# A change to a kernel

A Trainium2 kernel in Tile for eight cores. Each change is traced through the code before it is run; then its result is given, and at the end why.

## The inputs

From the reference program:

~~~python
D_MODEL = 1024
BATCH = 1
SEQ = 512
DEPTH = 1
LRU_HEADS = 8
LRU_BLOCK = D_MODEL // 8
D_LRU = LRU_HEADS * LRU_BLOCK
CONV_GROUPS = 4
D_CONV = CONV_GROUPS * (D_MODEL // 8)
D_MIX = D_LRU + D_CONV
D_IN = 2 * D_LRU + 3 * D_CONV
IN_SPLITS = (D_LRU, 2 * D_LRU, 2 * D_LRU + D_CONV, 2 * D_LRU + 2 * D_CONV)
LRU_CONV_W = 4
LRU_PADS = ((LRU_CONV_W - 1, 0), (0, LRU_CONV_W - 1))
LRU_C = 8.0
SHORT_CONV_W = 3
PEER_HEADS = 8
PEER_QDIM = 256
PEER_HALF = PEER_QDIM // 2
N_KEYS = 128
N_EXPERTS = N_KEYS * N_KEYS
PEER_TOPK = 16
PEER_CHUNK = 128
LN_EPS = 1e-5
RMS_EPS = 1e-6
ALPHA = (2.0 * DEPTH) ** 0.25
BETA = (8.0 * DEPTH) ** -0.25
kernel_name = "hymba_griffin_shortconv_peer_encoder_block"
_drawn_inputs = setup_float32
def setup_float32(seed: int = 0) -> dict:
    key = jax.random.key(0)
    ks = jax.random.split(key, 28)
    f32 = jnp.float32
    L = DEPTH
    def nrm(k, shape, scale):
        return jax.random.normal(k, shape, f32) * scale
    a0 = jax.random.uniform(ks[10], (L, 2, D_LRU), f32, minval=0.9, maxval=0.999)
    p = a0 ** (1.0 / LRU_C)
    lam = jnp.log(p) - jnp.log1p(-p)
    return {
        "x": nrm(ks[0], (BATCH, SEQ, D_MODEL), 1.0),
        "ln_emb_g": 1.0 + nrm(ks[1], (D_MODEL,), 0.02),
        "ln_emb_b": nrm(ks[2], (D_MODEL,), 0.02),
        "w_in": nrm(ks[3], (L, D_MODEL, D_IN), D_MODEL ** -0.5),
        "lru_conv_w": nrm(ks[4], (L, 2, LRU_CONV_W, D_LRU), LRU_CONV_W ** -0.5),
        "lru_conv_b": nrm(ks[5], (L, 2, D_LRU), 0.01),
        "lru_wa": nrm(ks[6], (L, 2, LRU_HEADS, LRU_BLOCK, LRU_BLOCK), LRU_BLOCK ** -0.5),
        "lru_ba": nrm(ks[7], (L, 2, D_LRU), 0.01),
        "lru_wx": nrm(ks[8], (L, 2, LRU_HEADS, LRU_BLOCK, LRU_BLOCK), LRU_BLOCK ** -0.5),
        "lru_bx": nrm(ks[9], (L, 2, D_LRU), 0.01),
        "lru_lambda": lam,
        "conv_w": nrm(ks[11], (L, SHORT_CONV_W, D_CONV), SHORT_CONV_W ** -0.5),
        "norm_lru_g": 1.0 + nrm(ks[12], (L, D_LRU), 0.02),
        "norm_conv_g": 1.0 + nrm(ks[13], (L, D_CONV), 0.02),
        "w_out": nrm(ks[14], (L, D_MIX, D_MODEL), BETA * D_MIX ** -0.5),
        "ln1_g": 1.0 + nrm(ks[15], (L, D_MODEL), 0.02),
        "ln1_b": nrm(ks[16], (L, D_MODEL), 0.02),
        "peer_wq": nrm(ks[17], (L, D_MODEL, PEER_HEADS * PEER_QDIM), D_MODEL ** -0.5),
        "peer_k1": nrm(ks[18], (L, N_KEYS, PEER_HALF), PEER_HALF ** -0.5),
        "peer_k2": nrm(ks[19], (L, N_KEYS, PEER_HALF), PEER_HALF ** -0.5),
        "peer_u": nrm(ks[20], (L, N_EXPERTS, D_MODEL), D_MODEL ** -0.5),
        "peer_v": nrm(ks[21], (L, N_EXPERTS, D_MODEL), BETA),
        "ln2_g": 1.0 + nrm(ks[22], (L, D_MODEL), 0.02),
        "ln2_b": nrm(ks[23], (L, D_MODEL), 0.02),
    }
def setup_float32(seed=0):
    import zlib
    import numpy as np
    out = dict(_drawn_inputs(seed))
    spreads = {}
    factors = {'lru_ba': 20.279, 'lru_bx': 6.741, 'norm_conv_g': 2.694, 'ln2_g': 7.967, 'ln2_b': 8.217}
    for name, (base, spread) in spreads.items():
        noise = np.random.default_rng([zlib.crc32(name.encode()), seed]).standard_normal(out[name].shape)
        drawn = base * np.exp(spread * noise) if base else spread * noise
        out[name] = __import__('jax').numpy.asarray(drawn.astype(out[name].dtype))
    for name, factor in factors.items():
        out[name] = (out[name] * factor).astype(out[name].dtype)
    return out
def setup_inputs():
    return {k: jnp.asarray(v).astype(jnp.bfloat16) for k, v in setup_float32(0).items()}
~~~

## The kernel

This version passes the check below.

~~~python
from contextlib import ExitStack
import concourse.bass as bass
import concourse.tile as tile
from concourse import mybir
from concourse.masks import make_identity
AF = mybir.ActivationFunctionType
ALU = mybir.AluOpType
AX = mybir.AxisListType
F32 = mybir.dt.float32
BF = mybir.dt.bfloat16
I32 = mybir.dt.int32
FH = mybir.dt.float16
U32 = mybir.dt.uint32
ALPHA = 2.0 ** 0.25
GROUPS = [list(range(8))]
C8 = ("core_a", "core_b", "hbm")
NEG = -3.0e38
def input_shard_spec():
    return {
        "lru_wa": (None, None, C8, None, None),
        "lru_wx": (None, None, C8, None, None),
        "lru_conv_w": (None, None, None, C8),
        "lru_conv_b": (None, None, C8),
        "lru_ba": (None, None, C8),
        "lru_bx": (None, None, C8),
        "lru_lambda": (None, None, C8),
        "conv_w": (None, None, C8),
        "norm_lru_g": (None, C8),
        "norm_conv_g": (None, C8),
        "peer_u": (None, C8, None),
        "peer_v": (None, C8, None),
    }
def kernel(tc, ins, outs):
    nc = tc.nc
    out = outs[0]
    V, A, P, T = nc.vector, nc.scalar, nc.gpsimd, nc.tensor
    pid = nc.sync.partition_id()
    D = nc.sync.dma_start
    es = ExitStack()
    es.enter_context(tc.manual_schedule())
    P0 = es.enter_context(tc.sbuf_pool(name="p0", bufs=1))
    PS = es.enter_context(tc.psum_pool(name="ps", bufs=2))
    def mm(name):
        return PS.tile([128, 512], F32, name=name, tag="mm", bufs=4)
    def sm(name):
        return PS.tile([128, 512], F32, name=name, tag="sm", bufs=2)
    def tp(name, dt=BF):
        return PS.tile([128, 1024], dt, name=name, tag="tp", bufs=2)
    identf = P0.tile([128, 128], F32, name="identf")
    identb = P0.tile([128, 128], BF, name="identb")
    onesf = P0.tile([128, 128], F32, name="onesf")
    onesb = P0.tile([128, 1], BF, name="onesb")
    identh = P0.tile([128, 128], FH, name="identh")
    sel64 = P0.tile([128, 64], BF, name="sel64")
    f64 = P0.tile([128, 64], F32, name="f64")
    f32_ = P0.tile([128, 32], F32, name="f32")
    f16 = P0.tile([128, 16], F32, name="f16")
    pair2 = P0.tile([128, 2, 64], F32, name="pair2")
    pair4 = P0.tile([128, 4, 32], F32, name="pair4")
    sel32 = P0.tile([128, 32], BF, name="sel32")
    iotaI = P0.tile([128, 128], I32, name="iotaI")
    iota16 = P0.tile([128, 16], BF, name="iota16")
    hmask = P0.tile([128, 2], BF, name="hmask")
    yr = P0.tile([128, 8, 64], FH, name="yr")
    ycr = P0.tile([64, 8, 64], FH, name="ycr")
    str_ = P0.tile([128, 8, 2], F32, name="str")
    H1T = P0.tile([128, 8, 8, 64], FH, name="H1T")
    UT = P0.tile([128, 16, 8, 128], BF, name="UT")
    h1 = P0.tile([128, 512], F32, name="h1")
    hT = P0.tile([128, 8, 64], FH, name="hT")
    h1c = P0.tile([128, 4, 256], F32, name="h1c")
    g2 = P0.tile([128, 256], BF, name="g2")
    b2 = P0.tile([128, 256], BF, name="b2")
    kk = P0.tile([128, 2, 128], BF, name="kk")
    kT = P0.tile([128, 2, 128], BF, name="kT")
    rq = es.enter_context(tc.sbuf_pool(name="wqp", bufs=1, side="right"))
    wq = rq.tile([128, 8, 2048], BF, name="wq")
    wqf = wq[:].rearrange("p a c -> p (a c)")
    rs = ExitStack()
    W = rs.enter_context(tc.sbuf_pool(name="wp", bufs=1, side="right"))
    g1 = W.tile([128, 512], BF, name="g1")
    b1 = W.tile([128, 512], BF, name="b1")
    wol = W.tile([128, 8, 1024], BF, name="wol")
    woc = W.tile([64, 8, 1024], BF, name="woc")
    hres = W.tile([128, 512], F32, name="hres")
    e1 = ExitStack()
    E = e1.enter_context(tc.sbuf_pool(name="early", bufs=1))
    make_identity(nc, identf[:])
    V.tensor_copy(identb[:], identf[:])
    zt = P0.tile([128, 512], BF, name="zt")
    V.memset(zt[:], 0.0)
    VG = E.tile([16, 128], BF, name="VG")
    VR = E.tile([21, 128], BF, name="VR")
    xt = E.tile([128, 4, 1024], BF, name="xt")
    win = E.tile([128, 8, 448], BF, name="win")
    wiv = ins["w_in"][0].rearrange("(a p) c -> p a c", p=128)
    def x_load(i):
        D(out=xt[:, i, :], in_=ins["x"][0, i * 128:(i + 1) * 128, :])
    V.memset(VR[:], 0.0)
    vrl = [
        (VR[0:8, :], ins["lru_conv_w"][0].rearrange("d k c -> (d k) c")),
        (VR[8:10, :], ins["lru_conv_b"][0]),
        (VR[14:16, :], ins["lru_lambda"][0]),
        (VR[10:12, :], ins["lru_ba"][0]),
        (VR[12:14, :], ins["lru_bx"][0]),
        (VR[16:17, :], ins["norm_lru_g"][:, :]),
        (VR[17:20, 0:64], ins["conv_w"][0]),
        (VR[20:21, 0:64], ins["norm_conv_g"][:, :]),
    ]
    for o, i_ in vrl:
        nc.gpsimd.dma_start(out=o, in_=i_)
    D(out=VG[0:8, :], in_=ins["ln_emb_g"][:].rearrange("(r c) -> r c", r=8))
    x_load(0)
    D(out=VG[8:16, :], in_=ins["ln_emb_b"][:].rearrange("(r c) -> r c", r=8))
    for i in range(1, 4):
        x_load(i)
    D(out=win[:, :, 0:128], in_=wiv[:, :, bass.ds(pid * 128, 128)])
    wa = E.tile([128, 2, 128], BF, name="wa")
    wx = E.tile([128, 2, 128], BF, name="wx")
    D(out=wa[:], in_=ins["lru_wa"][0].rearrange("d h i j -> i (d h) j"))
    for n, off in enumerate((2560, 3072)):
        D(out=win[:, :, 256 + n * 64:320 + n * 64], in_=wiv[:, :, bass.ds(pid * 64 + off, 64)])
    D(out=wx[:], in_=ins["lru_wx"][0].rearrange("d h i j -> i (d h) j"))
    D(out=win[:, :, 128:256], in_=wiv[:, :, bass.ds(pid * 128 + 1024, 128)])
    D(out=win[:, :, 384:448], in_=wiv[:, :, bass.ds(pid * 64 + 2048, 64)])
    def bcast(t, ap, q):
        n = 1024 // q
        D(out=t[:], in_=ap.rearrange("(q c) -> q c", q=q).unsqueeze(1).to_broadcast([q, 128 // q, n]))
    un = [UT[:, j].rearrange("p a b -> p (a b)") for j in range(16)]
    def u_load(j):
        D(out=un[j], in_=ins["peer_u"][0, j * 128:(j + 1) * 128, :])
    def u_tile(j, eng):
        ps = tp("ups")
        for dt in range(8):
            T.transpose(ps[:, dt * 128:(dt + 1) * 128], un[j][:, dt * 128:(dt + 1) * 128], identb[:])
        src = ps[:].rearrange("p (a b) -> p a b", a=8)
        if eng is A:
            A.copy(UT[:, j, :, :], src)
        else:
            V.tensor_copy(UT[:, j, :, :], src)
    xo = E.tile([128, 512], BF, name="xo")
    g0 = E.tile([128, 512], BF, name="g0")
    b0 = E.tile([128, 512], BF, name="b0")
    for n in range(2):
        D(out=xo[n * 64:(n + 1) * 64, :], in_=ins["x"][0, bass.ds(pid * 64, 64), n * 512:(n + 1) * 512])
    bcast(g0, ins["ln_emb_g"][:], 2)
    bcast(b0, ins["ln_emb_b"][:], 2)
    for j in range(4):
        u_load(j)
    D(out=kk[:, 0, :], in_=ins["peer_k1"][0])
    D(out=kk[:, 1, :], in_=ins["peer_k2"][0])
    D(out=woc[:], in_=ins["w_out"][0, 1024:1536, :].rearrange("(r p) d -> p r d", p=64))
    for n in range(2):
        D(out=wol[:, n * 4:(n + 1) * 4, :],
          in_=ins["w_out"][0, n * 512:(n + 1) * 512, :].rearrange("(r p) d -> p r d", p=128))
    wqv = ins["peer_wq"][0].rearrange("(a p) c -> p a c", p=128)
    def q_cols(t, dt, n):
        return t[:, dt, :].rearrange("p (g n c) -> p g n c", g=2, n=2)[:, :, n, :]
    def q_load(dt, n):
        D(out=q_cols(wq[:], dt, n), in_=q_cols(wqv, dt, n))
    V.memset(onesf[:], 1.0)
    V.memset(onesb[:], 1.0)
    P.iota(iotaI[:], [[1, 128]], base=0, channel_multiplier=0)
    P.iota(iota16[:], [[1, 16]], base=0, channel_multiplier=0, allow_small_or_imprecise_dtypes=True)
    P.memset(h1c[:], 0.0)
    eps = P0.tile([128, 2], F32, name="eps")
    V.memset(eps[:, 0:1], 1e-5)
    V.memset(eps[:, 1:2], 1e-6)
    warm = P0.tile([128, 2], F32, name="warm")
    V.memset(warm[:], 1.0)
    A.activation(warm[:, 0:1], warm[:, 1:2], AF.Sqrt)
    V.tensor_tensor(f64[:], identf[:, 0:64], identf[:, 64:128], ALU.add)
    V.tensor_tensor(f32_[:], f64[:, 0:32], f64[:, 32:64], ALU.add)
    V.tensor_tensor(f16[:], f32_[:, 0:16], f32_[:, 16:32], ALU.add)
    V.tensor_copy(sel64[:], f64[:])
    V.tensor_copy(identh[:], identf[:])
    V.memset(sel32[:], 0.0)
    V.tensor_copy(sel32[:, 0:16], f16[:])
    V.tensor_scalar(pair2[:], f64[:].unsqueeze(1).to_broadcast([128, 2, 64]), 0.5, None, ALU.mult)
    V.tensor_scalar(pair4[:], f32_[:].unsqueeze(1).to_broadcast([128, 4, 32]), 0.25, None, ALU.mult)
    V.memset(hmask[:], 0.0)
    V.memset(hmask[0:64, 0:1], 1.0)
    V.memset(hmask[64:128, 1:2], 1.0)
    def ln_moments(pool, src, name):
        st = pool.tile([128, 6], F32, name=name + "s")
        V.bn_stats(st[:], src)
        m = pool.tile([128, 2], F32, name=name + "m")
        V.bn_aggr(m[:], st[:])
        V.scalar_tensor_tensor(m[:, 1:2], m[:, 0:1], m[:, 0:1], m[:, 1:2], ALU.mult, ALU.add)
        return m
    def ln_var(pool, m, pair, name):
        ps = sm(name + "p")
        T.matmul(ps[:, 0:2], pair[:].rearrange("p a b -> p (a b)"), m[:], start=True, stop=True)
        r = pool.tile([128, 4], F32, name=name + "r")
        V.tensor_copy(r[:, 0:2], ps[:, 0:2])
        V.scalar_tensor_tensor(r[:, 2:3], r[:, 0:1], r[:, 0:1], r[:, 1:2], ALU.mult, ALU.subtract)
        A.activation(r[:, 2:3], r[:, 2:3], AF.Sqrt, scale=-1.0, bias=eps[:, 0:1])
        return r
    def ln_rstd(r):
        V.reciprocal(r[:, 3:4], r[:, 2:3])
        return r[:, 0:1], r[:, 3:4]
    def ln_finish(pool, m, pair, name):
        return ln_rstd(ln_var(pool, m, pair, name))
    def ln_stats(pool, src, pair, name):
        return ln_finish(pool, ln_moments(pool, src, name), pair, name)
    def busy(n):
        ps = sm("busy")
        for _ in range(n):
            T.matmul(ps[:], identb[:], zt[:], start=True, stop=True)
    ones2 = E.tile([5, 128], BF, name="ones2")
    V.memset(ones2[:], 0.0)
    V.memset(ones2[0:2, :], 1.0)
    GB = E.tile([128, 8, 5], BF, name="GB")
    gb16 = E.tile([128, 8], BF, name="gb16")
    V.memset(GB[:], 0.0)
    wg = E.tile([128, 8, 448], BF, name="wg")
    def wscale(c0, n):
        P.tensor_tensor(wg[:, :, c0:c0 + n], win[:, :, c0:c0 + n],
                        gb16[:].unsqueeze(2).to_broadcast([128, 8, n]), ALU.mult)
    mv = E.tile([128, 4, 2], F32, name="mv")
    xT = E.tile([128, 8, 512], BF, name="xT")
    busy(5)
    for i in range(4):
        ps = tp("xps")
        for dt in range(8):
            T.transpose(ps[:, dt * 128:(dt + 1) * 128], xt[:, i, dt * 128:(dt + 1) * 128], identb[:])
        A.copy(xT[:, :, i * 128:(i + 1) * 128], ps[:].rearrange("p (a b) -> p a b", a=8))
        st = E.tile([128, 2, 6], F32, name="st", bufs=2)
        for s in range(2):
            V.bn_stats(st[:, s, :], xt[:, i, s * 512:(s + 1) * 512])
        V.bn_aggr(mv[:, i, :], st[:])
        if i == 0:
            vps = PS.tile([128, 1024], BF, name="vps", tag="sm", bufs=2)
            T.transpose(vps[:, 0:16], VG[:], identb[0:16, 0:16])
            V.tensor_scalar(GB[:, :, 2], vps[:, 0:8], -1.0, None, ALU.mult)
            V.tensor_scalar(GB[:, :, 3], vps[:, 0:8], -1.0, None, ALU.mult)
            V.tensor_copy(GB[:, :, 4], vps[:, 8:16])
            V.tensor_copy(gb16[:], vps[:, 0:8])
        if i == 1:
            busy(1)
    wscale(0, 128)
    wscale(256, 128)
    vps2 = PS.tile([128, 1024], BF, name="vps2", tag="sm", bufs=2)
    T.transpose(vps2[:, 0:21], VR[:], identb[0:21, 0:21])
    std = E.tile([128, 4], F32, name="std")
    A.activation(std[:], mv[:, :, 1], AF.Sqrt, bias=eps[:, 0:1])
    VC = E.tile([128, 21], F32, name="VC")
    hb = E.tile([128, 4], F32, name="hb")
    dw = E.tile([128, 8, 128], BF, name="dw")
    dwc = E.tile([64, 3, 64], BF, name="dwc")
    def col(i, n=128):
        return VC[0:n, i:i + 1]
    def dwk(k0, k1):
        for k in range(k0, k1):
            V.tensor_scalar(dw[:, k, :], identb[:], col(k), None, ALU.mult)
    st5 = E.tile([128, 4, 5], BF, name="st5")
    V.tensor_copy(VC[:], vps2[:, 0:21])
    V.tensor_copy(st5[:, :, 2], mv[:, :, 0])
    V.tensor_tensor(st5[:, :, 3], mv[:, :, 0], st5[:, :, 2], ALU.subtract)
    rstd = E.tile([128, 4], F32, name="rstd")
    V.reciprocal(rstd[:], std[:])
    V.tensor_copy(st5[:, :, 0], rstd[:])
    V.tensor_copy(st5[:, :, 4], std[:])
    V.tensor_tensor(st5[:, :, 1], rstd[:], st5[:, :, 0], ALU.subtract)
    dwk(0, 2)
    CB = E.tile([5, 448], BF, name="CB")
    rowsb = E.tile([5, 512], BF, name="rowsb")
    Rb = E.tile([128, 512], F32, name="Rb")
    def cproj(c0, n):
        ps = sm("cps")
        for dt in range(8):
            T.matmul(ps[0:5, 0:n], GB[:, dt, :], win[:, dt, c0:c0 + n], start=dt == 0, stop=dt == 7)
        return ps
    def cstore(ps, c0, n):
        A.copy(CB[:, c0:c0 + n], ps[0:5, 0:n])
    def zmore(ps, c0, n, d0, d1=8):
        for dt in range(d0, d1):
            T.matmul(ps[0:n, :], wg[:, dt, c0:c0 + n], xT[:, dt, :], start=dt == 0, stop=False)
    def zbegin(c0, n, name, d1=8):
        ps = mm(name)
        zmore(ps, c0, n, 0, d1)
        return ps
    def zend(ps, c0, n):
        T.matmul(ps[0:n, :], CB[:, c0:c0 + n], rowsb[:], start=False, stop=True)
        return ps
    cstore(cproj(0, 128), 0, 128)
    cps = cproj(256, 128)
    zx = zbegin(0, 128, "zx", 5)
    rps = tp("rps")
    for i in range(4):
        T.transpose(rps[0:5, i * 128:(i + 1) * 128], st5[:, i, :], identb[:])
    zmore(zx, 0, 128, 5)
    V.tensor_copy(rowsb[:], rps[0:5, 0:512])
    cstore(cps, 256, 128)
    spl = E.tile([128, 2], F32, name="spl")
    A.activation(spl[:], VC[:, 14:16], AF.Softplus, scale=-1.0)
    c4 = E.tile([128, 2], F32, name="c4")
    Rps = mm("Rps")
    T.matmul(Rps[:], ones2[:], rowsb[:], start=True, stop=True)
    zend(zx, 0, 128)
    A.copy(Rb[:], Rps[:])
    cpg = cproj(128, 128)
    cpb = cproj(384, 64)
    A.activation(warm[:, 0:1], warm[:, 1:2], AF.Exp)
    dwk(2, 4)
    V.tensor_scalar(hb[:], VC[:, 10:14], 0.5, None, ALU.mult)
    col1 = tc.collective(replica_groups=GROUPS, shared_outs=[yr[:], ycr[:], str_[:], H1T[:]], sems=4)
    cc = col1.__enter__()
    sy, sc_, sst, sh = cc.sems
    xrp = E.tile([128, 518], FH, name="xrp")
    P.memset(xrp[:, 0:3], 0.0)
    P.memset(xrp[:, 515:518], 0.0)
    V.tensor_tensor(xrp[:, 3:515], zx[:], Rb[:], ALU.mult)
    dwk(4, 8)
    V.tensor_copy(CB[:, 128:256], cpg[0:5, 0:128])
    V.tensor_copy(CB[:, 384:448], cpb[0:5, 0:64])
    V.tensor_scalar(c4[:], spl[:], -4.0, None, ALU.mult)
    R2 = E.tile([64, 512], F32, name="R2")
    wscale(128, 128)
    wscale(384, 64)
    P.tensor_tensor(R2[:], Rb[0:64, :], Rb[0:64, :], ALU.mult)
    for k in range(3):
        P.tensor_scalar(dwc[:, k, :], identb[0:64, 0:64], col(17 + k, 64), None, ALU.mult)
    pp = E.tile([64, 514], FH, name="pp")[:]
    P.memset(pp[:, 0:1], 0.0)
    P.memset(pp[:, 513:514], 0.0)
    xc = E.tile([128, 2, 512], FH, name="xc")
    pcv = []
    for d in range(2):
        ps = mm("cv")
        for k in range(4):
            o = k + 3 * d
            T.matmul(ps[:], dw[:, d * 4 + k, :], xrp[:, o:o + 512], start=k == 0, stop=k == 3)
        pcv.append(ps)
    A.activation(xc[:, 0, :], pcv[0][:], AF.Identity, bias=col(8))
    V.tensor_scalar(xc[:, 1, :], pcv[1][:], col(9), None, ALU.add)
    xtf = xt[:].rearrange("p a b -> p (a b)")
    th = xtf[:, 0:2048].bitcast(F32).rearrange("p (k t) -> p k t", k=2)
    uu = xtf[:, 2048:3072].bitcast(FH).rearrange("p (k t) -> p k t", k=2)
    ah = xtf[:, 3072:4096].bitcast(FH).rearrange("p (k t) -> p k t", k=2)
    aa = E.tile([128, 2, 512], F32, name="aa")
    a2 = E.tile([128, 2, 512], F32, name="a2")
    hh = E.tile([128, 2, 512], FH, name="hh")
    cxs = E.tile([64, 512], F32, name="cxs")
    pri = []
    for w_, n in ((wa, "r"), (wx, "i")):
        for d in range(2):
            ps = mm("r" + n)
            T.matmul(ps[:], w_[:, d, :], xc[:, d, :], start=True, stop=True)
            pri.append(ps)
    for d in range(2):
        A.activation(th[:, d, :], pri[d][:], AF.Tanh, scale=0.5, bias=hb[:, d:d + 1])
        A.activation(aa[:, d, :], th[:, d, :], AF.Exp, scale=c4[:, d:d + 1], bias=c4[:, d:d + 1])
        V.scalar_tensor_tensor(a2[:, d, :], aa[:, d, :], -0.25, aa[:, d, :], ALU.mult, ALU.mult)
        V.tensor_scalar(a2[:, d, :], a2[:, d, :], 0.25, 1e-30, ALU.add, ALU.max)
    for d in range(2):
        A.activation(uu[:, d, :], pri[2 + d][:], AF.Tanh, scale=0.5, bias=hb[:, 2 + d:3 + d])
        V.scalar_tensor_tensor(uu[:, d, :], uu[:, d, :], 1.0, xc[:, d, :], ALU.add, ALU.mult)
    zcx = zend(zbegin(256, 128, "zcx"), 256, 128)
    zg_ = zend(zbegin(128, 128, "zg"), 128, 128)
    zcb = zend(zbegin(384, 64, "zcb"), 384, 64)
    zg = E.tile([128, 512], F32, name="zg")
    gl = E.tile([128, 512], FH, name="gl")
    zcs = E.tile([64, 512], F32, name="zcs")
    A.copy(cxs[:], zcx[64:128, :])
    A.activation(warm[:, 0:1], warm[:, 1:2], AF.Sqrt)
    for d in range(2):
        A.activation(ah[:, d, :], a2[:, d, :], AF.Sqrt)
    V.tensor_tensor(cxs[:], zcx[0:64, :], cxs[:], ALU.mult)
    P.tensor_tensor(pp[:, 1:513], cxs[:], R2[:], ALU.mult)
    A.copy(zg[:], zg_[:])
    P.tensor_tensor(zg[:], zg[:], Rb[:], ALU.mult)
    A.activation(warm[:, 0:1], warm[:, 1:2], AF.Gelu_apprx_tanh)
    A.activation(gl[:], zg[:], AF.Gelu_apprx_tanh)
    A.copy(zcs[:], zcb[0:64, :])
    P.tensor_tensor(zcs[:], zcs[:], Rb[0:64, :], ALU.mult)
    u_tile(0, A)
    kps = tp("kps")
    for i in range(2):
        T.transpose(kps[:, i * 128:(i + 1) * 128], kk[:, i, :], identb[:])
    A.copy(kT[:], kps[:, 0:256].rearrange("p (a b) -> p a b", a=2))
    pcc = mm("pcc")
    for k in range(3):
        T.matmul(pcc[0:64, :], dwc[:, k, :], pp[:, k:k + 512], start=k == 0, stop=k == 2)
    busy(2)
    V.tensor_tensor(uu[:, 0, :], uu[:, 0, :], ah[:, 0, :], ALU.mult)
    V.tensor_tensor_scan(hh[:, 0, :], aa[:, 0, :], uu[:, 0, :], 0.0, ALU.mult, ALU.add)
    V.tensor_tensor(uu[:, 1, :], uu[:, 1, :], ah[:, 1, :], ALU.mult)
    V.tensor_tensor_scan(hh[:, 1, ::-1], aa[:, 1, ::-1], uu[:, 1, ::-1], 0.0, ALU.mult, ALU.add)
    ycs = E.tile([64, 8, 64], FH, name="ycs")
    ycq = E.tile([64, 512], BF, name="ycq")
    yl = E.tile([128, 512], FH, name="yl")
    yc = E.tile([64, 512], FH, name="yc")
    ys = E.tile([128, 8, 64], FH, name="ys")
    ysq = E.tile([128, 512], BF, name="ysq")
    V.tensor_tensor(yl[:], hh[:, 0, :], hh[:, 1, :], ALU.add)
    V.tensor_tensor(yl[:], yl[:], gl[:], ALU.mult)
    V.tensor_scalar(ys[:].rearrange("p a b -> p (a b)"), yl[:], col(16), None, ALU.mult)
    inc_y = cc.remote_dma_broadcast_einops(yr[:], ys[:], remote_sem=sy, rearrange="R p S f -> S p R f")
    A.activation(ysq[:], yl[:], AF.Square)
    V.tensor_tensor(yc[:], pcc[0:64, :], zcs[:], ALU.mult)
    V.tensor_scalar(ycs[:].rearrange("p a b -> p (a b)"), yc[:], col(20, 64), None, ALU.mult)
    inc_c = cc.remote_dma_broadcast_einops(ycr[:], ycs[:], remote_sem=sc_, rearrange="R p S f -> S p R f")
    sps = sm("sps")
    for n in range(2):
        o = sps[n * 64:(n + 1) * 64, :]
        for j in range(8):
            T.matmul(o[:, 2 * j:2 * j + 1], ysq[:, j * 64:(j + 1) * 64], onesb[:], start=True, stop=True)
    A.activation(ycq[:], yc[:], AF.Square)
    A.activation(warm[:, 0:1], warm[:, 1:2], AF.Sqrt)
    busy(2)
    for n in range(2):
        o = sps[n * 64:(n + 1) * 64, :]
        for j in range(8):
            T.matmul(o[:, 2 * j + 1:2 * j + 2], ycq[:, j * 64:(j + 1) * 64], onesb[0:64, :], start=True, stop=True)
    sts = E.tile([128, 8, 2], F32, name="sts")
    V.tensor_copy(sts[:], sps[:, 0:16].rearrange("p (a b) -> p a b", a=8))
    inc_s = cc.remote_dma_broadcast_einops(str_[:], sts[:], remote_sem=sst, rearrange="R p S f -> S p R f")
    P.memset(un[4][:, 0:1], 0.0)
    cc.wait_inc(sy, inc_y, acquire=[yr[:]])
    cc.wait_inc(sc_, inc_c, acquire=[ycr[:]])
    cc.wait_inc(sst, inc_s, acquire=[str_[:]])
    mu0, rr0 = ln_stats(E, xo[:], pair2, "l0")
    busy(3)
    V.scalar_tensor_tensor(hres[:], xo[:], mu0, g0[:], ALU.subtract, ALU.mult)
    V.scalar_tensor_tensor(hres[:], hres[:], rr0, b0[:], ALU.mult, ALU.add)
    V.tensor_scalar(hres[:], hres[:], ALPHA, None, ALU.mult)
    e1.close()
    L = es.enter_context(tc.sbuf_pool(name="late", bufs=1, reuse_waits="tile"))
    ACTT = L.tile([128, 16, 512], BF, name="ACTT")
    Gr = L.tile([128, 4, 8, 256], BF, name="Gr")
    VV = L.tile([128, 16, 1024], BF, name="VV")
    iota = L.tile([128, 128, 16], BF, name="iota")
    bcast(g1, ins["ln1_g"][0], 2)
    bcast(b1, ins["ln1_b"][0], 2)
    for j in range(4, 6):
        u_load(j)
    for dt in range(8):
        q_load(dt, 0)
    for dt in range(8):
        q_load(dt, 1)
    pl = mm("pl")
    pc = mm("pc")
    for r in range(8):
        for n in range(2):
            T.matmul(pl[n * 64:(n + 1) * 64, :], yr[:, r, :], wol[:, r, n * 512:(n + 1) * 512], start=r == 0, stop=r == 7)
    for r in range(8):
        for n in range(2):
            T.matmul(pc[n * 64:(n + 1) * 64, :], ycr[:, r, :], woc[:, r, n * 512:(n + 1) * 512], start=r == 0, stop=r == 7)
    st2 = W.tile([128, 2], F32, name="st2")
    V.tensor_reduce(st2[:], str_[:].rearrange("p r k -> p k r"), AX.X, ALU.add)
    A.activation(st2[:, 0:1], st2[:, 0:1], AF.Sqrt, scale=1.0 / 1024, bias=eps[:, 1:2])
    A.activation(st2[:, 1:2], st2[:, 1:2], AF.Sqrt, scale=1.0 / 512, bias=eps[:, 1:2])
    rms = W.tile([128, 2], F32, name="rms")
    V.reciprocal(rms[:], st2[:])
    pre = W.tile([128, 512], F32, name="pre")
    V.scalar_tensor_tensor(pre[:], pl[:], rms[:, 0:1], hres[:], ALU.mult, ALU.add)
    V.scalar_tensor_tensor(pre[:], pc[:], rms[:, 1:2], pre[:], ALU.mult, ALU.add)
    u_tile(1, A)
    u_tile(2, A)
    r1 = ln_var(W, ln_moments(W, pre[:], "l1"), pair2, "l1")
    u_tile(3, A)
    busy(5)
    mu, rr = ln_rstd(r1)
    V.scalar_tensor_tensor(h1[:], pre[:], mu, g1[:], ALU.subtract, ALU.mult)
    hi = W.tile([128, 512], FH, name="hi")
    V.scalar_tensor_tensor(hi[:], h1[:], rr, b1[:], ALU.mult, ALU.add)
    V.scalar_tensor_tensor(h1[:], h1[:], rr, b1[:], ALU.mult, ALU.add)
    ps = tp("hps", FH)
    for k in range(4):
        T.transpose(ps[:, k * 128:(k + 1) * 128], hi[:, k * 128:(k + 1) * 128], identh[:])
    A.copy(hT[:].rearrange("p (n k) t -> p k n t", n=2),
           ps[:, 0:512].rearrange("p (k n t) -> p k n t", k=4, n=2))
    inc = cc.remote_dma_broadcast_einops(H1T[:], hT[:], remote_sem=sh, repeat="R p a b -> S p R a b")
    P.memset(un[6][:, 0:1], 0.0)
    cc.wait_inc(sh, inc, acquire=[H1T[:]])
    col1.__exit__(None, None, None)
    P.iota(iota[:], [[1, 128], [0, 16]], base=0, channel_multiplier=0, allow_small_or_imprecise_dtypes=True)
    def v_load(q):
        D(out=VV[:, q * 2:(q + 1) * 2, :],
          in_=ins["peer_v"][0, q * 256:(q + 1) * 256, :].rearrange("(a p) d -> p a d", p=128))
    for j in range(6, 16):
        u_load(j)
    for q in range(8):
        v_load(q)
    for q in range(4):
        for ch in range(4):
            o = (q // 2) * 64 + ch * 16
            D(out=h1c[q * 32:q * 32 + 16, ch, :], in_=h1[o:o + 16, (q % 2) * 256:(q % 2) * 256 + 256])
    bcast(g2, ins["ln2_g"][0], 4)
    bcast(b2, ins["ln2_b"][0], 4)
    rs.close()
    M = es.enter_context(tc.sbuf_pool(name="mid", bufs=1, side="right", reuse_waits="tile"))
    Yr = M.tile([128, 4, 1024], BF, name="Yr")
    FIN = M.tile([128, 4, 8, 256], BF, name="FIN")
    qh = M.tile([128, 1024], FH, name="qh")
    S = M.tile([128, 8, 128], F32, name="S")
    vv = M.tile([128, 8, 16], F32, name="vv")
    ii = M.tile([128, 8, 16], I32, name="ii")
    i_f = M.tile([128, 8, 16], BF, name="i_f")
    cd = M.tile([128, 4, 112], F32, name="cd")
    tv = M.tile([128, 4, 16], F32, name="tv")
    def q_part(qp, b):
        h4, hf = b // 2, b % 2
        for hg in range(2):
            o = ((b % 4) * 2 + hg) * 64
            c = (hg * 4 + h4) * 256 + hf * 128
            for dt in range(8):
                T.matmul(qp[:, o:o + 64], wq[:, dt, c:c + 128], hT[:, dt, :], start=dt == 0, stop=dt == 7)
    def q_out(qp, n):
        A.copy(qh[:, n * 512:(n + 1) * 512], qp[:])
    def scores(n):
        ps = mm("sc")
        for b in range(4):
            o = (n * 4 + b) * 128
            T.matmul(ps[:, b * 128:(b + 1) * 128], qh[:, o:o + 128], kT[:, b % 2, :], start=True, stop=True)
        V.scalar_tensor_tensor(S[:, n * 4:(n + 1) * 4, :].bitcast(I32),
                               ps[:].rearrange("p (a b) -> p a b", a=4).bitcast(I32), -128,
                               iotaI[:].unsqueeze(1).to_broadcast([128, 4, 128]), ALU.bitwise_and, ALU.bitwise_or)
    def topk1(n):
        for b in range(n * 4, n * 4 + 4):
            V.max(vv[:, b, 0:8], S[:, b, :])
            V.match_replace(S[:, b, :], vv[:, b, 0:8], S[:, b, :], NEG)
            V.max(vv[:, b, 8:16], S[:, b, :])
    def topk2(n):
        hs = slice(n * 2, n * 2 + 2)
        v1, v2 = vv[:, n * 4:n * 4 + 4:2, :], vv[:, n * 4 + 1:n * 4 + 4:2, :]
        V.tensor_tensor(cd[:, hs, 0:64].rearrange("p h (a b) -> p h a b", a=4),
                        v1[:, :, 0:4].unsqueeze(3).to_broadcast([128, 2, 4, 16]),
                        v2.unsqueeze(2).to_broadcast([128, 2, 4, 16]), ALU.add)
        V.tensor_tensor(cd[:, hs, 64:112].rearrange("p h (a b) -> p h a b", a=12),
                        v1[:, :, 4:16].unsqueeze(3).to_broadcast([128, 2, 12, 4]),
                        v2[:, :, 0:4].unsqueeze(2).to_broadcast([128, 2, 12, 4]), ALU.add)
        V.scalar_tensor_tensor(cd[:, hs, :].bitcast(I32), cd[:, hs, :].bitcast(I32), -128,
                               iotaI[:, 0:112].unsqueeze(1).to_broadcast([128, 2, 112]),
                               ALU.bitwise_and, ALU.bitwise_or)
        for h in range(n * 2, n * 2 + 2):
            V.max(tv[:, h, 0:8], cd[:, h, :])
            V.match_replace(cd[:, h, :], tv[:, h, 0:8], cd[:, h, :], NEG)
            V.max(tv[:, h, 8:16], cd[:, h, :])
    q0 = mm("q0")
    for b in range(4):
        q_part(q0, b)
    q_out(q0, 0)
    A.activation(warm[:, 0:1], warm[:, 1:2], AF.Gelu)
    col2 = tc.collective(replica_groups=GROUPS, shared_outs=[Gr[:], Yr[:], FIN[:]], sems=12)
    cc = col2.__enter__()
    sems = cc.sems
    def act(j, parts=()):
        ps = mm("ac")
        for dt in range(8):
            T.matmul(ps[:].rearrange("p (r t) -> p r t", r=8), UT[:, j, dt, :], H1T[:, :, dt, :],
                     start=dt == 0, stop=dt == 7)
            if dt % 4 == 3 and len(parts) > dt // 4:
                parts[dt // 4]()
        A.activation(ACTT[:, j, :], ps[:], AF.Gelu)
    u_tile(4, A)
    q1 = mm("q1")
    for b in range(4, 8):
        q_part(q1, b)
    q_out(q1, 1)
    scores(0)
    topk1(0)
    topk2(0)
    u_tile(5, A)
    act(0)
    scores(1)
    topk1(1)
    topk2(1)
    for j in range(1, 4):
        act(j)
    u_tile(6, A)
    act(4)
    u_tile(7, A)
    act(5)
    for j in range(8, 10):
        u_tile(j, A)
    act(6)
    V.tensor_scalar(ii[:], vv[:].bitcast(I32), 127, None, ALU.bitwise_and)
    V.tensor_copy(i_f[:], ii[:])
    val = M.tile([128, 3, 64], BF, name="val")
    ex = M.tile([128, 4, 16], F32, name="ex")
    V.tensor_tensor(ex[:], tv[:], tv[:, :, 0:1].to_broadcast([128, 4, 16]), ALU.subtract)
    A.activation(ex[:], ex[:], AF.Exp)
    pos_ = M.tile([128, 64], I32, name="pos")
    pos = pos_[:]
    V.tensor_scalar(pos, tv[:].rearrange("p h k -> p (h k)").bitcast(I32), 127, None, ALU.bitwise_and)
    s4 = M.tile([128, 64], I32, name="s4")
    s2_ = M.tile([128, 64], I32, name="s2")
    am = M.tile([128, 64], BF, name="am")
    bm = M.tile([128, 64], I32, name="bm")
    bmf = M.tile([128, 64], BF, name="bmf")
    V.tensor_scalar(s4[:], pos, 4, None, ALU.arith_shift_right)
    V.tensor_scalar(s2_[:], pos, 2, None, ALU.arith_shift_right)
    V.scalar_tensor_tensor(am[:], s2_[:], -12.0, s4[:], ALU.add, ALU.max)
    V.tensor_scalar(bm[:], pos, 64.0, 12.0, ALU.is_lt, ALU.mult)
    V.scalar_tensor_tensor(bm[:], bm[:], 3, pos, ALU.bitwise_or, ALU.bitwise_and)
    V.tensor_copy(bmf[:], bm[:])
    for w, (src, off) in enumerate(((am, 0), (bmf, 1))):
        eq = S[:].rearrange("p b k -> p (b k)").bitcast(BF)[:, w * 1024:w * 1024 + 1024].rearrange(
            "p (h k a) -> p h k a", h=4, k=16)
        V.tensor_tensor(eq, src[:].rearrange("p (h k) -> p h k", h=4).unsqueeze(3).to_broadcast([128, 4, 16, 16]),
                        iota16[:].unsqueeze(1).unsqueeze(1).to_broadcast([128, 4, 16, 16]), ALU.is_equal)
        V.tensor_tensor(eq, eq, i_f[:, off::2, :].unsqueeze(2).to_broadcast([128, 4, 16, 16]), ALU.mult)
        with nc.allow_low_precision(reason="sum with a single nonzero term, an integer below 128"):
            V.tensor_reduce(val[:, w, :].rearrange("p (h k) -> p h k", h=4), eq, AX.X, ALU.add)
    zz = M.tile([128, 4], F32, name="zz")
    V.tensor_reduce(zz[:], ex[:], AX.X, ALU.add)
    V.reciprocal(zz[:], zz[:])
    V.tensor_tensor(val[:, 2, :].rearrange("p (h k) -> p h k", h=4), ex[:],
                    zz[:].unsqueeze(2).to_broadcast([128, 4, 16]), ALU.mult)
    pad = M.tile([128, 3, 2, 64], BF, name="pad")
    V.tensor_tensor(pad[:], val[:].unsqueeze(2).to_broadcast([128, 3, 2, 64]),
                    hmask[:].unsqueeze(1).unsqueeze(3).to_broadcast([128, 3, 2, 64]), ALU.mult)
    for j in range(7, 10):
        u_tile(j + 3, A)
        act(j)
    for j in range(13, 16):
        u_tile(j, A)
    ips = sm("ips")
    for q in range(3):
        T.matmul(ips[:, q * 64:(q + 1) * 64], pad[:, q, :, :].rearrange("p a b -> p (a b)"), sel64[:], start=True, stop=True)
    ID = M.tile([128, 3, 64], BF, name="ID")
    V.tensor_copy(ID[:], ips[:, 0:192].rearrange("p (a b) -> p a b", a=3))
    def wqv_(o):
        return wqf[:, o * 2048:(o + 1) * 2048]
    onehot = {}
    def hot(ch):
        o1 = wqv_(ch % 2).rearrange("p (i t) -> p i t", t=16)
        o2 = wqv_(2 + ch % 2).rearrange("p (i t) -> p i t", t=16)
        ts = slice(ch * 16, (ch + 1) * 16)
        def bc(q):
            return ID[:, q, ts].unsqueeze(1).to_broadcast([128, 128, 16])
        V.tensor_tensor(o1, iota[:], bc(0), ALU.is_equal)
        V.tensor_tensor(o2, iota[:], bc(1), ALU.is_equal)
        V.tensor_tensor(o1, o1, bc(2), ALU.mult)
        onehot[ch] = (o1, o2)
    def gate_part(ch, t4):
        def run():
            o1, o2 = onehot[ch]
            gs = wqv_(4 + ch % 2).rearrange("p (c i t) -> p c i t", c=8, i=16)
            ps = sm("gp")
            for t in range(4):
                tt = t4 * 4 + t
                T.matmul(ps[:, t * 128:(t + 1) * 128], o2[:, :, tt], o1[:, :, tt], start=True, stop=True)
            A.copy(gs[:, :, :, t4 * 4:t4 * 4 + 4].rearrange("p c i t -> p t (c i)"),
                   ps[:].rearrange("p (t c) -> p t c", t=4))
        return run
    def gsend(ch):
        gs = wqv_(4 + ch % 2).rearrange("p (c f) -> p c f", c=8)
        return cc.remote_dma_broadcast_einops(Gr[:, ch, :, :], gs, remote_sem=sems[ch], rearrange="R p S f -> S p R f")
    def gwait(ch, inc):
        cc.wait_inc(sems[ch], inc, acquire=[Gr[:, ch, :, :]])
    gas = {}
    def gact(ch, half):
        if half == 0:
            gas[ch] = wqv_(6 + ch % 2).rearrange("p (j r t) -> p j r t", j=16, r=8)
        js = slice(half * 8, half * 8 + 8)
        V.tensor_tensor(gas[ch][:, js], Gr[:, ch, :, :].rearrange("p r (j t) -> p j r t", j=16)[:, js],
                        ACTT[:].rearrange("p j (r t) -> p j r t", r=8)[:, js, :, ch * 16:(ch + 1) * 16], ALU.mult)
    hot(0)
    hot(1)
    act(10, [gate_part(0, 0), gate_part(0, 1)])
    act(11, [gate_part(0, 2), gate_part(0, 3)])
    gi = [gsend(0)]
    hot(2)
    act(12, [gate_part(1, 0), gate_part(1, 1)])
    act(13, [gate_part(1, 2), gate_part(1, 3)])
    gi.append(gsend(1))
    gwait(0, gi[0])
    gact(0, 0)
    hot(3)
    act(14)
    act(15)
    gact(0, 1)
    A.activation(warm[:, 0:1], warm[:, 1:2], AF.Sqrt)
    fin_inc = {}
    def vpart(ch, py, j0, j1):
        ga = gas[ch]
        for j in range(j0, j1):
            for n in range(2):
                T.matmul(py[n][:], ga[:, j, :, :].rearrange("p r t -> p (r t)"), VV[:, j, n * 512:(n + 1) * 512],
                         start=j == 0, stop=j == 15)
    def vsend(ch, py):
        yo = wqv_(ch % 2)[:, 0:1024]
        A.copy(yo[:, 0:512], py[0][:])
        V.tensor_copy(yo[:, 512:1024], py[1][:])
        return cc.remote_dma_broadcast_einops(Yr[:, ch, :], yo, remote_sem=sems[4 + ch],
                                              rearrange="R (S p) f -> S (R p) f")
    x2t = {}
    def ln2a(ch):
        pf = sm("pf")
        for q in range(4):
            T.matmul(pf[q * 32:(q + 1) * 32, 0:256], sel32[:], Yr[:, ch, q * 256:(q + 1) * 256], start=True, stop=True)
        x2 = M.tile([128, 256], F32, name="x2", bufs=2)
        V.scalar_tensor_tensor(x2[:], h1c[:, ch, :], ALPHA, pf[:, 0:256], ALU.mult, ALU.add)
        x2t[ch] = (x2, ln_moments(M, x2[:], f"l2{ch}"))
    def ln2b(ch):
        x2, m = x2t[ch]
        mu, rr = ln_finish(M, m, pair4, f"l2{ch}")
        V.scalar_tensor_tensor(x2[:], x2[:], mu, g2[:], ALU.subtract, ALU.mult)
        fo = M.tile([128, 256], BF, name="fo", bufs=2)
        V.scalar_tensor_tensor(fo[:], x2[:], rr, b2[:], ALU.mult, ALU.add)
        fin_inc[ch] = cc.remote_dma_broadcast_einops(FIN[:, ch, :, :], fo[:], remote_sem=sems[8 + ch],
                                                     repeat="R p f -> S p R f")
    ov = out[0].rearrange("(r c t) (q d) -> c q t r d", r=8, c=4, q=4)
    def store(ch):
        cc.wait_inc(sems[8 + ch], fin_inc[ch], acquire=[FIN[:, ch, :, :]])
        for q in range(4):
            D(out=ov[ch, q], in_=FIN[q * 32:q * 32 + 16, ch, :, :])
    for ch in range(4):
        py = [mm("y0"), mm("y1")]
        if ch == 0:
            for k in range(2):
                for t4 in range(4):
                    vpart(ch, py, k * 4 + t4, k * 4 + t4 + 1)
                    gate_part(2 + k, t4)()
                gi.append(gsend(2 + k))
                gwait(1 + k, gi[1 + k])
            vpart(ch, py, 8, 10)
        else:
            vpart(ch, py, 0, 5)
        if ch > 0:
            cc.wait_inc(sems[3 + ch], yinc, acquire=[Yr[:, ch - 1, :]])
            ln2a(ch - 1)
        if ch > 0:
            vpart(ch, py, 5, 10)
            ln2b(ch - 1)
        if ch < 3:
            gact(ch + 1, 0)
            gact(ch + 1, 1)
        vpart(ch, py, 10, 16)
        if ch == 0:
            gwait(3, gi[3])
        yinc = vsend(ch, py)
        if ch > 0:
            store(ch - 1)
    cc.wait_inc(sems[7], yinc, acquire=[Yr[:, 3, :]])
    ln2a(3)
    ln2b(3)
    store(3)
    col2.__exit__(None, None, None)
    es.close()
~~~

## The check

Each version is built for the chip and then run in the instruction-level simulator with its race detector on. The run must end, and the outputs must be finite and agree with the reference within bounds. A version can fail by a data race, a semaphore race, a deadlock, NaN or inf, wrong values, a read of memory that it has not written, or a refusal by the build. The simulator fills memory that was never written with NaN and refuses most reads of bytes that still belong to an earlier tile. Tile gives a tile its slot at its first write; tiles of one tag take their slots in the order in which the code first writes them, while other ready work may be reordered; a deadlock over slots is found when the kernel is built.

## Change 1, to the kernel above

~~~diff
--- before.py
+++ after.py
@@ -90,31 +90,33 @@
     zt = P0.tile([128, 512], BF, name="zt")
     V.memset(zt[:], 0.0)
     VG = E.tile([16, 128], BF, name="VG")
-    VR = E.tile([21, 128], BF, name="VR")
+    VR = E.tile([12, 128], BF, name="VR")
+    VS = E.tile([9, 128], BF, name="VS")
     xt = E.tile([128, 4, 1024], BF, name="xt")
     win = E.tile([128, 8, 448], BF, name="win")
     wiv = ins["w_in"][0].rearrange("(a p) c -> p a c", p=128)
     def x_load(i):
         D(out=xt[:, i, :], in_=ins["x"][0, i * 128:(i + 1) * 128, :])
-    V.memset(VR[:], 0.0)
+    V.memset(VS[:], 0.0)
     vrl = [
         (VR[0:8, :], ins["lru_conv_w"][0].rearrange("d k c -> (d k) c")),
         (VR[8:10, :], ins["lru_conv_b"][0]),
-        (VR[14:16, :], ins["lru_lambda"][0]),
-        (VR[10:12, :], ins["lru_ba"][0]),
-        (VR[12:14, :], ins["lru_bx"][0]),
-        (VR[16:17, :], ins["norm_lru_g"][:, :]),
-        (VR[17:20, 0:64], ins["conv_w"][0]),
-        (VR[20:21, 0:64], ins["norm_conv_g"][:, :]),
+        (VR[10:12, :], ins["lru_lambda"][0]),
+        (VS[0:2, :], ins["lru_ba"][0]),
+        (VS[2:4, :], ins["lru_bx"][0]),
+        (VS[4:5, :], ins["norm_lru_g"][:, :]),
+        (VS[5:8, 0:64], ins["conv_w"][0]),
+        (VS[8:9, 0:64], ins["norm_conv_g"][:, :]),
     ]
     for o, i_ in vrl:
         nc.gpsimd.dma_start(out=o, in_=i_)
     D(out=VG[0:8, :], in_=ins["ln_emb_g"][:].rearrange("(r c) -> r c", r=8))
     x_load(0)
     D(out=VG[8:16, :], in_=ins["ln_emb_b"][:].rearrange("(r c) -> r c", r=8))
-    for i in range(1, 4):
-        x_load(i)
+    x_load(1)
     D(out=win[:, :, 0:128], in_=wiv[:, :, bass.ds(pid * 128, 128)])
+    x_load(2)
+    x_load(3)
     wa = E.tile([128, 2, 128], BF, name="wa")
     wx = E.tile([128, 2, 128], BF, name="wx")
     D(out=wa[:], in_=ins["lru_wa"][0].rearrange("d h i j -> i (d h) j"))
@@ -160,9 +162,6 @@
         D(out=q_cols(wq[:], dt, n), in_=q_cols(wqv, dt, n))
     V.memset(onesf[:], 1.0)
     V.memset(onesb[:], 1.0)
-    P.iota(iotaI[:], [[1, 128]], base=0, channel_multiplier=0)
-    P.iota(iota16[:], [[1, 16]], base=0, channel_multiplier=0, allow_small_or_imprecise_dtypes=True)
-    P.memset(h1c[:], 0.0)
     eps = P0.tile([128, 2], F32, name="eps")
     V.memset(eps[:, 0:1], 1e-5)
     V.memset(eps[:, 1:2], 1e-6)
@@ -191,14 +190,14 @@
     def ln_var(pool, m, pair, name):
         ps = sm(name + "p")
         T.matmul(ps[:, 0:2], pair[:].rearrange("p a b -> p (a b)"), m[:], start=True, stop=True)
-        r = pool.tile([128, 4], F32, name=name + "r")
-        V.tensor_copy(r[:, 0:2], ps[:, 0:2])
-        V.scalar_tensor_tensor(r[:, 2:3], r[:, 0:1], r[:, 0:1], r[:, 1:2], ALU.mult, ALU.subtract)
-        A.activation(r[:, 2:3], r[:, 2:3], AF.Sqrt, scale=-1.0, bias=eps[:, 0:1])
-        return r
-    def ln_rstd(r):
-        V.reciprocal(r[:, 3:4], r[:, 2:3])
-        return r[:, 0:1], r[:, 3:4]
+        r = pool.tile([128, 2], F32, name=name + "r")
+        V.tensor_scalar(r[:, 0:1], ps[:, 0:1], ps[:, 0:1], ps[:, 1:2], ALU.mult, ALU.subtract)
+        A.activation(r[:, 0:1], r[:, 0:1], AF.Sqrt, scale=-1.0, bias=eps[:, 0:1])
+        return ps[:, 0:1], r
+    def ln_rstd(mr):
+        mu, r = mr
+        V.reciprocal(r[:, 1:2], r[:, 0:1])
+        return mu, r[:, 1:2]
     def ln_finish(pool, m, pair, name):
         return ln_rstd(ln_var(pool, m, pair, name))
     def ln_stats(pool, src, pair, name):
@@ -236,12 +235,10 @@
             V.tensor_scalar(GB[:, :, 3], vps[:, 0:8], -1.0, None, ALU.mult)
             V.tensor_copy(GB[:, :, 4], vps[:, 8:16])
             V.tensor_copy(gb16[:], vps[:, 0:8])
-        if i == 1:
-            busy(1)
     wscale(0, 128)
     wscale(256, 128)
     vps2 = PS.tile([128, 1024], BF, name="vps2", tag="sm", bufs=2)
-    T.transpose(vps2[:, 0:21], VR[:], identb[0:21, 0:21])
+    T.transpose(vps2[:, 0:12], VR[:], identb[0:12, 0:12])
     std = E.tile([128, 4], F32, name="std")
     A.activation(std[:], mv[:, :, 1], AF.Sqrt, bias=eps[:, 0:1])
     VC = E.tile([128, 21], F32, name="VC")
@@ -254,7 +251,7 @@
         for k in range(k0, k1):
             V.tensor_scalar(dw[:, k, :], identb[:], col(k), None, ALU.mult)
     st5 = E.tile([128, 4, 5], BF, name="st5")
-    V.tensor_copy(VC[:], vps2[:, 0:21])
+    V.tensor_copy(VC[:, 0:12], vps2[:, 0:12])
     V.tensor_copy(st5[:, :, 2], mv[:, :, 0])
     V.tensor_tensor(st5[:, :, 3], mv[:, :, 0], st5[:, :, 2], ALU.subtract)
     rstd = E.tile([128, 4], F32, name="rstd")
@@ -293,7 +290,7 @@
     V.tensor_copy(rowsb[:], rps[0:5, 0:512])
     cstore(cps, 256, 128)
     spl = E.tile([128, 2], F32, name="spl")
-    A.activation(spl[:], VC[:, 14:16], AF.Softplus, scale=-1.0)
+    A.activation(spl[:], VC[:, 10:12], AF.Softplus, scale=-1.0)
     c4 = E.tile([128, 2], F32, name="c4")
     Rps = mm("Rps")
     T.matmul(Rps[:], ones2[:], rowsb[:], start=True, stop=True)
@@ -303,15 +300,20 @@
     cpb = cproj(384, 64)
     A.activation(warm[:, 0:1], warm[:, 1:2], AF.Exp)
     dwk(2, 4)
-    V.tensor_scalar(hb[:], VC[:, 10:14], 0.5, None, ALU.mult)
+    vps3 = PS.tile([128, 1024], BF, name="vps3", tag="sm", bufs=2)
+    T.transpose(vps3[:, 0:9], VS[:], identb[0:9, 0:9])
     col1 = tc.collective(replica_groups=GROUPS, shared_outs=[yr[:], ycr[:], str_[:], H1T[:]], sems=4)
     cc = col1.__enter__()
     sy, sc_, sst, sh = cc.sems
     xrp = E.tile([128, 518], FH, name="xrp")
+    P.iota(iotaI[:], [[1, 128]], base=0, channel_multiplier=0)
+    P.iota(iota16[:], [[1, 16]], base=0, channel_multiplier=0, allow_small_or_imprecise_dtypes=True)
     P.memset(xrp[:, 0:3], 0.0)
     P.memset(xrp[:, 515:518], 0.0)
     V.tensor_tensor(xrp[:, 3:515], zx[:], Rb[:], ALU.mult)
     dwk(4, 8)
+    V.tensor_copy(VC[:, 12:21], vps3[:, 0:9])
+    V.tensor_scalar(hb[:], VC[:, 12:16], 0.5, None, ALU.mult)
     V.tensor_copy(CB[:, 128:256], cpg[0:5, 0:128])
     V.tensor_copy(CB[:, 384:448], cpb[0:5, 0:64])
     V.tensor_scalar(c4[:], spl[:], -4.0, None, ALU.mult)
@@ -319,9 +321,9 @@
     wscale(128, 128)
     wscale(384, 64)
     P.tensor_tensor(R2[:], Rb[0:64, :], Rb[0:64, :], ALU.mult)
+    pp = E.tile([64, 514], FH, name="pp")[:]
     for k in range(3):
         P.tensor_scalar(dwc[:, k, :], identb[0:64, 0:64], col(17 + k, 64), None, ALU.mult)
-    pp = E.tile([64, 514], FH, name="pp")[:]
     P.memset(pp[:, 0:1], 0.0)
     P.memset(pp[:, 513:514], 0.0)
     xc = E.tile([128, 2, 512], FH, name="xc")
@@ -348,6 +350,7 @@
             ps = mm("r" + n)
             T.matmul(ps[:], w_[:, d, :], xc[:, d, :], start=True, stop=True)
             pri.append(ps)
+    m0 = ln_moments(E, xo[:], "l0")
     for d in range(2):
         A.activation(th[:, d, :], pri[d][:], AF.Tanh, scale=0.5, bias=hb[:, d:d + 1])
         A.activation(aa[:, d, :], th[:, d, :], AF.Exp, scale=c4[:, d:d + 1], bias=c4[:, d:d + 1])
@@ -368,6 +371,7 @@
         A.activation(ah[:, d, :], a2[:, d, :], AF.Sqrt)
     V.tensor_tensor(cxs[:], zcx[0:64, :], cxs[:], ALU.mult)
     P.tensor_tensor(pp[:, 1:513], cxs[:], R2[:], ALU.mult)
+    r0 = ln_var(E, m0, pair2, "l0")
     A.copy(zg[:], zg_[:])
     P.tensor_tensor(zg[:], zg[:], Rb[:], ALU.mult)
     A.activation(warm[:, 0:1], warm[:, 1:2], AF.Gelu_apprx_tanh)
@@ -416,11 +420,12 @@
     sts = E.tile([128, 8, 2], F32, name="sts")
     V.tensor_copy(sts[:], sps[:, 0:16].rearrange("p (a b) -> p a b", a=8))
     inc_s = cc.remote_dma_broadcast_einops(str_[:], sts[:], remote_sem=sst, rearrange="R p S f -> S p R f")
+    P.memset(h1c[:], 0.0)
     P.memset(un[4][:, 0:1], 0.0)
     cc.wait_inc(sy, inc_y, acquire=[yr[:]])
     cc.wait_inc(sc_, inc_c, acquire=[ycr[:]])
     cc.wait_inc(sst, inc_s, acquire=[str_[:]])
-    mu0, rr0 = ln_stats(E, xo[:], pair2, "l0")
+    mu0, rr0 = ln_rstd(r0)
     busy(3)
     V.scalar_tensor_tensor(hres[:], xo[:], mu0, g0[:], ALU.subtract, ALU.mult)
     V.scalar_tensor_tensor(hres[:], hres[:], rr0, b0[:], ALU.mult, ALU.add)
@@ -461,8 +466,8 @@
     r1 = ln_var(W, ln_moments(W, pre[:], "l1"), pair2, "l1")
     u_tile(3, A)
     busy(5)
+    V.scalar_tensor_tensor(h1[:], pre[:], r1[0], g1[:], ALU.subtract, ALU.mult)
     mu, rr = ln_rstd(r1)
-    V.scalar_tensor_tensor(h1[:], pre[:], mu, g1[:], ALU.subtract, ALU.mult)
     hi = W.tile([128, 512], FH, name="hi")
     V.scalar_tensor_tensor(hi[:], h1[:], rr, b1[:], ALU.mult, ALU.add)
     V.scalar_tensor_tensor(h1[:], h1[:], rr, b1[:], ALU.mult, ALU.add)
@@ -612,11 +617,10 @@
     pad = M.tile([128, 3, 2, 64], BF, name="pad")
     V.tensor_tensor(pad[:], val[:].unsqueeze(2).to_broadcast([128, 3, 2, 64]),
                     hmask[:].unsqueeze(1).unsqueeze(3).to_broadcast([128, 3, 2, 64]), ALU.mult)
-    for j in range(7, 10):
+    for j in range(7, 9):
         u_tile(j + 3, A)
         act(j)
-    for j in range(13, 16):
-        u_tile(j, A)
+    u_tile(12, A)
     ips = sm("ips")
     for q in range(3):
         T.matmul(ips[:, q * 64:(q + 1) * 64], pad[:, q, :, :].rearrange("p a b -> p (a b)"), sel64[:], start=True, stop=True)
@@ -660,6 +664,9 @@
                         ACTT[:].rearrange("p j (r t) -> p j r t", r=8)[:, js, :, ch * 16:(ch + 1) * 16], ALU.mult)
     hot(0)
     hot(1)
+    act(9)
+    for j in range(13, 16):
+        u_tile(j, A)
     act(10, [gate_part(0, 0), gate_part(0, 1)])
     act(11, [gate_part(0, 2), gate_part(0, 3)])
     gi = [gsend(0)]
~~~

### Trace

1. The hunks, in order.
 - `VR` shrinks to 12 rows and `VS` (9 rows, memset) is new. The lambda rows move to VR 10:12. ba, bx, norm_lru_g, conv_w and norm_conv_g move to VS 0:9.
 - x loads 2 and 3 move behind the first `win` load.
 - The `iotaI`, `iota16` and `h1c` writes leave the early code.
 - `ln_var` reads PSUM directly, uses a `[128, 2]` tile `r`, and returns `ps[:, 0:1]` as the mean. `ln_rstd` unpacks a pair.
 - `busy(1)` goes. The `vps2` transpose takes 12 columns, `VC` is filled 0:12, and softplus reads 10:12.
 - New `vps3` (tag `sm`, bufs 2) comes after `cpg` and `cpb`. VC 12:21 and `hb` follow `dwk(4, 8)`. The iotas move behind the `xrp` creation, and the `pp` creation moves above the `dwc` loop.
 - `m0` and `r0` are computed early. The `h1c` memset comes after the stats send. `mu0, rr0` come from `r0`.
 - The h1 subtraction is placed before the reciprocal.
 - `act(9)` and transposes 13..15 move behind `hot(1)`.

2. Rows and indices. VR rows are 0:8 conv weights, 8:10 bias and 10:12 lambda, so all 12 are loaded and losing its memset leaves no gap. VS 0:2, 2:4, 4, 5:8 and 8 become VC 12:14, 14:16, 16, 17:20 and 20. `hb` from VC 12:16 gives ba, ba, bx, bx, which matches `hb[:, d]` and `hb[:, 2 + d]`. `col(16)`, `col(17 + k)` and `col(20)` keep their meaning. VS rows 5:9, columns 64:128, are zero from `V.memset(VS[:], 0.0)`. Indices close.

3. Operands of `ln_var`. `V.tensor_scalar(r[:, 0:1], ps[:, 0:1], ps[:, 0:1], ps[:, 1:2], ALU.mult, ALU.subtract)` has one PSUM tensor and two PSUM pointer scalars. The Trainium skill's PSUM page allows one PSUM tensor input on VectorE and says pointer scalars do not count. The two scalars share fp32. The value is mean² − E[x²], and scale −1.0 with eps under Sqrt gives the deviation. The arithmetic is right. The mean now lives in the PSUM tile, so that tile stays live until the subtraction that uses it.

4. Does the `sm` tag with two slots carry `vps3`? The lines in order:
 - `cpg = cproj(128, 128)` and `cpb = cproj(384, 64)` each write an `sm` tile.
 - `T.transpose(vps3[:, 0:9], VS[:], identb[0:9, 0:9])` is the first write of a third.
 - V then has `dwk(4, 8)`, `V.tensor_copy(VC[:, 12:21], vps3[:, 0:9])`, `hb`, and only then `V.tensor_copy(CB[:, 128:256], cpg[0:5, 0:128])` and `V.tensor_copy(CB[:, 384:448], cpb[0:5, 0:64])`.

 The earlier `cps` is read by `cstore(cps, 256, 128)`, so `cpg` and `cpb` can take both slots. Those slots come free only at the two CB copies. The transpose needs one of them. In VectorE order, the VC copy that waits for the transpose stands in front of the CB copies that would free the slot. This is a cycle: transpose waits for CB copy, CB copy waits behind VC copy, VC copy waits for transpose. Before the change the CB copies had no reader of a third `sm` tile in front of them.

5. Can reordering break that cycle? The CB copies do not use VC data, so a scheduler free to move them ahead could free `cpg`. The kernel enters `tc.manual_schedule()`, whose name points to the written order being kept; its body is not printed. Under the written order the cycle is certain.

6. The held mean `l0p` is a second place. `r0 = ln_var(E, m0, pair2, "l0")` takes an `sm` slot, and its last reader is `V.scalar_tensor_tensor(hres[:], xo[:], mu0, ...)`. In between, the `sm` users are `busy(2)` after `pcc`, then `sps`, a second `busy(2)`, and `busy(3)`.
 - The first `busy(2)` uses the other slot and ends.
 - `sps` takes that slot, written by the `ysq` matmuls.
 - The second `busy(2)` is first written before the `ycq` matmuls complete `sps`. It finds one slot with `l0p` and one with `sps`.
 - `sps` is released by `V.tensor_copy(sts[:], ...)`, which needs the `ycq` matmuls, which stand behind `busy(2)` on TensorE.
 - `l0p` is released by the hres operation, which stands behind that same `sts` copy on VectorE.

 Neither slot comes free in written order, so this is a second cycle. Before the change `l0p` was written after `sts` had been copied, so `sps` and `busy` had both slots. With strict rotation instead of any free slot, `sps` itself would wait on `l0p`, which is no better.

7. Other held means. For `l1`, `busy(5)` takes the other slot while `l1p` waits for the h1 subtraction, so two tiles suffice. For `l2{ch}`, `pf` is read by the x2 operation before the mean is formed, and the gate parts of the ch 0 trip precede any `ln2a`. Both fit.

8. Moved writes. `iotaI` is first read in `scores(0)` and `iota16` in the `eq` loop, both far later. The `h1c` memset precedes its DMAs in the `q`/`ch` loops, and `ln2a` reads it after them. `E`'s `VS` is written by memset and five DMAs before its transpose. `xo` is loaded before `m0` reads it. All are written before use.

9. `act(9)` after `hot(1)`. `hot` writes wq columns through `wqv_`, while `act(9)` reads `UT[:, 9]` and H1T, which are disjoint. The loop `range(7, 9)` transposes UT 10 and 11, then 12, and the later loop does 13..15. `act(10)` to `act(15)` follow their tiles. No fault here.

10. Weighing. Steps 4 and 6 each give a slot cycle in the written order, step 4 first. Breaking them would need, for the first, a change such as one of the CB copies moved ahead of the VC copy, and for the second the hres subtraction moved ahead of the `sts` copy. Values, indices and operand rules close. The likely result is a deadlock over `sm` slots found when the kernel is built; only a scheduler that hoists both sets of releases would let it pass.

Verdict before the run: it deadlocks (chance of passing: 13 in 100).

### Result

The version deadlocked.

~~~text
concourse.bass_interp.DeadlockException: Deadlock detected!
Tile vps3_382 (needed by I-383, InstMatmult from kernel.py::304) is waiting for a slot of tag 'sm' of pool 'ps' (bufs=2); all of that tag's slots are held by cps_361, cps_370.
If the tiles on a line above must be live at the same time, raise bufs= for their tag or give some of them another tag.
Core 0, ins I-397, InstTensorCopy from kernel.py::315 deadlocked waiting for instruction I-383, InstMatmult from kernel.py::304 to complete in instruction I-397
Core 0, ins I-398, InstTensorScalarPtr from kernel.py::316 deadlocked waiting for instruction I-397, InstTensorCopy from kernel.py::315 to complete in instruction I-398
Core 0, ins I-399, InstTensorCopy from kernel.py::317 deadlocked waiting for instruction I-398, InstTensorScalarPtr from kernel.py::316 to start in instruction I-399
Core 0, ins I-400, InstTensorCopy from kernel.py::318 deadlocked waiting for instruction I-399, InstTensorCopy from kernel.py::317 to start in instruction I-400
Core 0, ins I-401, InstTensorScalarPtr from kernel.py::319 deadlocked waiting for instruction I-400, InstTensorCopy from kernel.py::318 to start in instruction I-401
Core 0, ins I-407, InstTensorScalarPtr from kernel.py::326 deadlocked waiting for instruction I-397, InstTensorCopy from kernel.py::315 to complete in instruction I-407
Core 0, ins I-408, InstTensorScalarPtr from kernel.py::326 deadlocked waiting for instruction I-397, InstTensorCopy from kernel.py::315 to complete in instruction I-408
Core 0, ins I-408, InstTensorScalarPtr from kernel.py::326 deadlocked waiting for instruction I-407, InstTensorScalarPtr from kernel.py::326 to start in instruction I-408
Core 0, ins I-409, InstTensorScalarPtr from kernels/tile_own_e8094dc0ae4
~~~

## Trying a fix

Step 4 found it: I-383 (line 304) needs a slot for vps3_382; cps_361 and cps_370 are cpg and cpb, whose copies I-399 and I-400 (lines 317, 318) queue behind I-397 (line 315). Step 6's held l0p needs its mean copied to SBUF. The message is cut.

~~~diff
--- before.py
+++ after.py
@@ -313,8 +313,8 @@
     V.tensor_tensor(xrp[:, 3:515], zx[:], Rb[:], ALU.mult)
     dwk(4, 8)
+    V.tensor_copy(CB[:, 128:256], cpg[0:5, 0:128])
+    V.tensor_copy(CB[:, 384:448], cpb[0:5, 0:64])
     V.tensor_copy(VC[:, 12:21], vps3[:, 0:9])
     V.tensor_scalar(hb[:], VC[:, 12:16], 0.5, None, ALU.mult)
-    V.tensor_copy(CB[:, 128:256], cpg[0:5, 0:128])
-    V.tensor_copy(CB[:, 384:448], cpb[0:5, 0:64])
     V.tensor_scalar(c4[:], spl[:], -4.0, None, ALU.mult)
     R2 = E.tile([64, 512], F32, name="R2")
@@ -373,4 +373,6 @@
     P.tensor_tensor(pp[:, 1:513], cxs[:], R2[:], ALU.mult)
     r0 = ln_var(E, m0, pair2, "l0")
+    mc0 = E.tile([128, 1], F32, name="mc0")
+    V.tensor_copy(mc0[:], r0[0])
     A.copy(zg[:], zg_[:])
     P.tensor_tensor(zg[:], zg[:], Rb[:], ALU.mult)
@@ -426,5 +428,5 @@
     cc.wait_inc(sc_, inc_c, acquire=[ycr[:]])
     cc.wait_inc(sst, inc_s, acquire=[str_[:]])
-    mu0, rr0 = ln_rstd(r0)
+    mu0, rr0 = ln_rstd((mc0[:], r0[1]))
     busy(3)
     V.scalar_tensor_tensor(hres[:], xo[:], mu0, g0[:], ALU.subtract, ALU.mult)
~~~

The CB copies wait only for products issued before the transpose, so both slots come free for vps3. With mc0 holding the mean, l0p ends at two early VectorE reads, and sps and busy have two slots again. The new tile costs a few bytes per partition; VS and mc0 leave the SBUF total below its limit. A refusal of PSUM pointer scalars or another hidden fault remains possible, but the other slot orders close. Chance of passing: 87 in 100.

The patched version passed the check.

The run confirms that the three hunks together pass the check; the patched version was not run on a chip. The patch cures the build deadlock by freeing `cpg` and `cpb` before the reader of `vps3`. The two `mc0` hunks were not left out in any run of the first, so the second cycle is not proven. It gives up reading the `l0` mean straight from PSUM; `l1` and `l2{ch}` keep that part of the change.

## Why change 1 failed

A tile of a full tag can be first written once an earlier tile's last use has finished, so where that use and the new tile's reader are on one engine that keeps the written order, that use has to stand ahead of the new tile's reader. The message shows both halves: all of the tag's slots are held, and VectorE keeps the written order.

In the first kernel, `vps2` filled all 21 columns and was read before `cpg` existed, so no third `sm` tile came before the CB copies.

On a chip. The build stops while the instructions are being ordered, so no program exists and nothing reaches a chip.

The trace in hindsight. Step 4 decided it. Step 5 leaned on the unprinted body of `tc.manual_schedule()`; the message settles that doubt for VectorE, since I-399 waits for I-398 to start.

Step 6 named a second cycle, `l0p` held across `sps` and `busy(2)`. The build stopped at the first cycle and the try mended both at once, so no run shows the second, but the code supports it. The patched version lacks it, because `V.tensor_copy(mc0[:], r0[0])` lets `l0p` go early.

Step 10 is too narrow: "Breaking them would need" the hres subtraction "moved ahead of the `sts` copy". The patched version leaves that subtraction after it and removes the hold with the copy into `mc0`.

To carry over. When a change adds a tile to a tag whose slots are all held, check that for at least one of those slots the operations freeing it do not stand, on their engine, behind an operation that waits for the new tile.
